# A change to a kernel

A Trainium2 kernel in raw Bass. Each change is traced through the code before it is run; then its result is given, and at the end why.

## The inputs

From the reference program:

~~~python
D_MODEL = 1024
BATCH = 1
SEQ = 256
DEPTH = 2
NORM_EPS = 1e-6
CONV_WIDTH = 4
DN_HEADS = 4
DN_HEAD_DIM = 128
DN_WIDTH = DN_HEADS * DN_HEAD_DIM
DN_CHUNK = 64
MB_HEADS = 4
MB_HEAD_DIM = 128
MB_WIDTH = MB_HEADS * MB_HEAD_DIM
MB_BLOCK = 256
MB_TOP_K = 3
MB_QUERY_BLOCK = 16
MB_SCALE = MB_HEAD_DIM ** -0.5
ROPE_THETA = 500000.0
ROPE_DIMS = MB_HEAD_DIM // 4
LRU_WIDTH = 512
LRU_GROUPS = 8
LRU_GROUP_DIM = LRU_WIDTH // LRU_GROUPS
LRU_C = 8.0
N_BRANCH = 3
FFN_HIDDEN = -(-8 * D_MODEL // (3 * 256)) * 256
IN_SPLIT_WIDTHS = (DN_WIDTH, DN_WIDTH, DN_WIDTH, DN_WIDTH, DN_HEADS, DN_HEADS,
                   MB_WIDTH, MB_WIDTH, MB_WIDTH, LRU_WIDTH, LRU_WIDTH, N_BRANCH * D_MODEL)
IN_COLS = sum(IN_SPLIT_WIDTHS)
kernel_name = 'hybrid_deltanet_moba_rglru_block'
~~~

The reference program's inputs, by name, type and shape:

~~~text
x: float32 [1, 256, 1024]
norm_mix: float32 [2, 1024]
w_in: float32 [2, 1024, 7688]
b_gate: float32 [2, 3072]
dn_conv: float32 [2, 4, 1536]
dn_a_log: float32 [2, 4]
dn_dt_bias: float32 [2, 4]
dn_norm: float32 [2, 128]
dn_out: float32 [2, 512, 1024]
mb_out: float32 [2, 512, 1024]
lru_conv_w: float32 [2, 4, 512]
lru_conv_b: float32 [2, 512]
lru_w_r: float32 [2, 8, 64, 64]
lru_b_r: float32 [2, 512]
lru_w_i: float32 [2, 8, 64, 64]
lru_b_i: float32 [2, 512]
lru_lambda: float32 [2, 512]
lru_out: float32 [2, 512, 1024]
w_o: float32 [2, 1024, 1024]
norm_ffn: float32 [2, 1024]
ffn_in: float32 [2, 1024, 5632]
ffn_down: float32 [2, 2816, 1024]
norm_final: float32 [1024]
~~~

## The kernel

This version passes the check below. Parts that the changes do not touch are left out, as marked.

~~~python
from contextlib import ExitStack
import numpy as np
import concourse.bass as bass
from concourse import mybir
F32 = mybir.dt.float32
F32R = mybir.dt.float32r
I32 = mybir.dt.int32
ALU = mybir.AluOpType
ACT = mybir.ActivationFunctionType
AX = mybir.AxisListType.X
P = 128
D = 1024
T = 256
L = 2
# ... lines 15 to 17 left out
TAPS = 4
EPS = 1e-6
FFN = 2816
KT = D // P
HALF = 1024
C_IN = 30
C_Y = 6
C_WO = 4
PAIRS = FFN // 256
C_FFN = 3 * PAIRS
CH = C_IN + C_Y + C_WO + C_FFN
NH = 2 * CH
FFN0 = C_IN + C_Y + C_WO
# ... lines 31 to 33 left out
MV0 = 26
CONVS, LX = (2, 3, 0, 1, 4, 5), (12, 13)
# ... lines 36 to 39 left out
TQ, TK, TV, TMQ, TMK, TMV, TLX, TLY, TZ, TG = 0, 4, 8, 12, 16, 20, 24, 28, 32, 36
NT = 60
OFF = {}
def _place(names):
    at = 0
    for name, n in names:
        OFF[name] = at
        at += n
    return at
NPAR = _place([("conv", 16 * TAPS), ("convb", 4), ("br", 4), ("bi", 4), ("lam", 4),
# ... lines 50 to 56 stand in the diff
NCON = _at
class Signal:
    def __init__(self, sem, name, known):
        self.sem, self.name = sem, name
        self.marks = known.get(name, {})
        self.n, self.new, self.layer = 0, {}, -1
    def up(self, step=None, layer=None):
        self.n += 1
        if step is not None:
            self.mark(step, layer)
        return self.sem, 1
    def mark(self, step, layer=None):
        self.new[self.layer if layer is None else layer, step] = self.n
    def at(self, layer, step):
# ... lines 71 to 77 stand in the diff
            return ctx.enter_context(nc.sbuf_tensor(name, shape, dt))
        def sem(name):
            return ctx.enter_context(nc.semaphore(name))
        raw = sb("raw", [P, RING, HALF])
        whi = sb("whi", [P, RING, HALF], F32R)
        wlo = sb("wlo", [P, RING, HALF], F32R)
        x = sb("x", [P, 2, D])
        ahi = sb("ahi", [P, KT, T], F32R)
        alo = sb("alo", [P, KT, T], F32R)
        proj = sb("proj", [P, NT, T])
# ... lines 88 to 96 stand in the diff
        Rm = sb("Rm", [P, 8, SUB])
        inv = sb("inv", [P, 8, P])
        attnT = sb("attnT", [P, 8, P])
        Vb = sb("Vb", [P, 8, HD])
        Kend = sb("Kend", [P, HEADS, HD])
        small = sb("small", [P, 308])
        wab = sb("wab", [P, KT, 16], F32R)
# ... lines 104 to 112 stand in the diff
        AC = Signal(sem("scalar_done"), "ac", known)
        PO = Signal(sem("gpsimd_done"), "po", known)
        signals = (PE, DV, AC, PO)
        block = ctx.enter_context(nc.Block())
        def c_(name, n=None, p=slice(0, P)):
            return con[p, CON[name]:CON[name] + n]
        def p_(name, i=0, n=1, p=slice(0, P)):
            return par[p, OFF[name] + i:OFF[name] + i + n]
        sm = {}
        at = 0
# ... lines 123 to 130 left out
        def tiles(t, n, p=slice(0, P)):
            return proj[p, t:t + n, :]
        def flat(ap):
            return ap.rearrange("p a b -> p (a b)")
# ... lines 135 to 140 left out
        def each(ap, n):
            return ap.unsqueeze(2).broadcast_to([ap.shape[0], ap.shape[1], n])
        ROT, AB, E1, NC, N01, CM, XM = 48, 44, 36, 40, 42, 44, 46
        SQJ, XS = 52, 36
        PR, PT, VTOK = 48, 54, 8
# ... lines 146 to 148 left out
        JUNK, FINAL, XW = 44, TZ, 8
        lower, upper = slice(0, 64), slice(64, 128)
        halves = ((0, lower), (1, upper))
        def b3(i, g):
            return bank[i][:, :].rearrange("p (g c) -> p g c", g=g)
# ... lines 154 to 164 left out
        TH, HID = 0, 4
# ... lines 166 to 178 left out
            return bank[FM.index(c) % 2]
        def in_copied(c):
            if c in CONVS:
                return DV, ("conv", CONVS.index(c))
# ... lines 183 to 190 stand in the diff
        def _(sp):
            def load(m):
# ... lines 193 to 203 stand in the diff
            sp.dma_start(con[:, :], consts).then_inc(loaded_con, 16)
            load(4)
            for l in range(L):
                if l:
                    sp.wait_ge(*AC.at(l - 1, ("in", 29)))
                    sp.wait_ge(*DV.at(l - 1, ("mixed", 3)))
                sp.dma_start(par[:, :], params[l]).then_inc(loaded_par, 16)
                for k in range(NH):
                    if l * NH + k + RING < NM:
                        load(l * NH + k + RING)
# ... lines 214 to 221 stand in the diff
        def _(pe):
            def products(dst, wcol, m, hi, lo, first, last):
                pe.matmul(dst, whi_of(m)[:, wcol], hi, start=first, stop=False, skip_group_check=True)
                pe.matmul(dst, whi_of(m)[:, wcol], lo, start=False, stop=False, skip_group_check=True)
                return pe.matmul(dst, wlo_of(m)[:, wcol], hi, start=False, stop=last, skip_group_check=True)
            def wait_split(l, k):
                pe.wait_ge(*DV.at("w", ("lo", l * NH + k)))
            def cols(j):
                return slice(j * P, (j + 1) * P)
            def by_output(l, k, dst, start_kt):
                for i in range(4):
                    kt = start_kt + i
# ... lines 234 to 237 left out
            def y_half(l, k, base):
                c = k // 2 - C_IN
                br = c % 3
                for i in range(2):
                    kt = (k % 2) * 2 + i
# ... lines 243 to 247 left out
            def by_tokens(l, k, hi, lo, first):
                m = l * NH + k
                for t in range(2):
                    tok = slice(t * P, (t + 1) * P)
# ... lines 252 to 257 left out
            def by_tokens_last(l, k, hi, lo, between):
                for t in range(2):
                    tok = slice(t * P, (t + 1) * P)
# ... lines 261 to 273 left out
            def gate_up_first(l, k, q, between):
                for t in range(2):
                    tok = slice(t * P, (t + 1) * P)
                    for h in range(2):
                        m = l * NH + k - 1 + h
                        for n in range(2):
                            kt, col = 2 * (q - 1 + h) + n, slice(n * 512, (n + 1) * 512)
                            pe.wait_ge(*DV.at(l, ("ffn", "lo", t, kt)))
# ... lines 282 to 295 left out
            def gate_up(l, k, j, q):
                m = l * NH + k
                for t in range(2):
                    tok = slice(t * P, (t + 1) * P)
# ... lines 300 to 302 left out
                    for n in range(2):
                        kt, col = 2 * q + n, slice(n * 512, (n + 1) * 512)
# ... lines 305 to 312 left out
                else:
                    PE.mark(("bulk", k))
            def turn_hidden(l, j):
                for t in range(2):
# ... lines 317 to 336 stand in the diff
                m, tok = l * NH + k, slice(t * P, (t + 1) * P)
                for n in range(2):
                    kt, col = 2 * q + n, slice(n * 512, (n + 1) * 512)
                    if k < 4:
                        pe.wait_ge(*DV.at(l, ("mix", "lo", t, kt)))
                    pe.matmul(dst, ahi[:, kt, tok], whi_of(m)[:, col], start=kt == 0, stop=False, skip_group_check=True)
                    pe.matmul(dst, ahi[:, kt, tok], wlo_of(m)[:, col], start=False, stop=False, skip_group_check=True)
                    ins = pe.matmul(dst, alo[:, kt, tok], whi_of(m)[:, col], start=False, stop=kt == KT - 1, skip_group_check=True)
# ... lines 345 to 366 left out
                if q < 3:
                    ins.then_inc(*PE.up(("bulk", k)))
                else:
                    PE.mark(("bulk", k))
# ... lines 371 to 391 stand in the diff
                    pe.wait_ge(*DV.at(l, "gcol"))
                    pe.wait_ge(*DV.at(l, ("zs", 1)))
                    for g in range(8):
                        ins = turn(4, g, sm["gcol"][:, g:g + 1].broadcast_to([P, P]))
# ... lines 396 to 408 left out
                if k == 15:
                    pe.wait_ge(*AC.at(l, "dif"))
                    for g in range(8):
                        h, m = divmod(g, 2)
                        tok = proj[:, TK + h, m * P:(m + 1) * P]
                        ins = exact(b3(4 + g // 4, 4)[:, g % 4, :], tok, tok)
                    ins.then_inc(*PE.up("kk"))
                if k == 21:
                    pe.wait_ge(*AC.at(l, "kend"))
                    for g in range(8):
                        h, m = divmod(g, 2)
# ... lines 420 to 426 stand in the diff
                        h, m = divmod(g, 2)
                        ins = turn(2, g, proj[:, TV + h, m * P:(m + 1) * P])
                    ins.then_inc(*PE.up("vT"))
# ... lines 430 to 453 left out
                if k == 31:
# ... lines 455 to 457 left out
                    for h in range(HEADS):
                        exact(b3(6, 4)[:, h, :], proj[:, TMQ + h, 0:P], proj[:, TMK + h, 0:P])
                        ins = exact(bank[2 + h // 2][:, (h % 2) * T:(h % 2 + 1) * T], proj[:, TMQ + h, P:T], proj[:, TMK + h, :])
                    ins.then_inc(*PE.up("scores"))
                if k == 35:
                    pe.wait_ge(*DV.at(l, "probs"))
# ... lines 464 to 470 stand in the diff
                    vt, pt = wide(VTOK, 4), wide(PT, 6)
                    for h in range(HEADS):
                        d0 = bank[2 + h // 2][:, (h % 2) * T:(h % 2) * T + P]
                        d1 = bank[2 + h // 2][:, (h % 2) * T + P:(h % 2 + 1) * T]
                        exact(d0, vt[:, h, :], pt[:, h, :])
                        exact(d1, vt[:, h, :], pt[:, 4 + 2 * h, :], True, False)
                        ins = exact(d1, vt[:, 4 + h, :], pt[:, 5 + 2 * h, :], False, True)
# ... lines 478 to 523 left out
                        for m in range(2):
                            ins = turn(6, 2 * h + m, wide(OZ, 4)[:, 4 * m + h, :])
                    ins.then_inc(*PE.up("oT"))
# ... lines 527 to 536 stand in the diff
                        if k == 0:
                            z_tokens(l)
                        side(l, k)
                        continue
                    wait_split(l, k)
                    if MV0 <= k < MV0 + 4:
# ... lines 543 to 598 left out
        def _(act):
            def hi(m):
                act.wait_ge(*landed(m))
                if m >= RING:
                    act.wait_ge(*PE.at((m - RING) // NH, ("bulk", (m - RING) % NH)))
                act.copy(whi_of(m), raw_of(m)).then_inc(*AC.up(("hi", m), "w"))
            def square(l, t, c):
                act.activation(flat(tiles(JUNK + 4 * t + 2 * c, 2)), x[:, t, c * 512:(c + 1) * 512], ACT.Square,
                               accum_out=sm["s4"][:, 2 * t + c:2 * t + c + 1]).then_inc(*AC.up(("sq4", t, c)))
            def x_round(l, step, nidx, t, kts):
                tok = slice(t * P, (t + 1) * P)
# ... lines 610 to 624 stand in the diff
                hi(l * NH + AHEAD - 1 if l else 0)
                x_scaled(l, 0)
                x_round(l, "mix", 2 * l, 0, (0, 1))
                if l == 0:
                    hi(1)
                x_round(l, "mix", 2 * l, 0, (2, 3, 4, 5))
                if l == 0:
                    hi(2)
# ... lines 633 to 639 stand in the diff
                if l == 0:
                    hi(3)
                x_scaled(l, 1)
                x_round(l, "mix", 2 * l, 1, range(KT))
            def ffn_norm(l):
                for t in range(2):
                    x_round(l, "ffn", 2 * l + 1, t, range(KT))
                for t in range(2):
                    squares("ffn", t)
            def wab_hi(l):
                if l == 0:
                    act.wait_ge(loaded_ab, 16)
                act.copy(wab[:, :, 0:8], rab[:, l, :, :]).then_inc(*AC.up("wabh"))
# ... lines 653 to 655 left out
            def taps(l, k):
                if k in CONV_AT:
# ... lines 658 to 661 left out
                    for i in range(2):
                        act.activation(tmp[:, c % 2, i * T:(i + 1) * T], in_bank(CONVS[c])[:, i * T:(i + 1) * T], ACT.Copy,
                                       scale=p_("conv", TAPS * (2 * CONVS[c] + i) + 3)).then_inc(*AC.up(("tap", c)))
                if k in (AT[12] + 2, AT[13] + 2):
# ... lines 666 to 669 left out
                    for i in range(2):
                        t = 2 * (c - 12) + i
                        act.activation(proj[:, XC + t, :], in_bank(c)[:, i * T:(i + 1) * T], ACT.Identity, bias=p_("convb", t),
                                       scale=p_("conv", TAPS * (12 + t) + 3)).then_inc(*AC.up(("xtap", c - 12)))
            def side(l, k):
                if k == 0:
                    wab_hi(l)
                if k == 3:
                    act.wait_ge(loaded_par, l * 16 + 16)
                    act.activation(sm["anex"], p_("alog", 0, 4), ACT.Exp).then_inc(*AC.up("anex"))
                if k == 5:
                    act.wait_ge(*DV.at(l, "aabs"))
                    act.activation(sm["e"], sm["vabs"], ACT.Exp, scale=-1.0).then_inc(*AC.up())
                    act.activation(sm["bcol"], sm["bcol"], ACT.Tanh, scale=0.5).then_inc(*AC.up("aexp"))
                if k - 1 in CONV_AT:
                    c = CONV_AT.index(k - 1)
                    act.wait_ge(*DV.at(l, ("conv", c)))
                    act.activation(tmq[:, :], tmp[:, c % 2, :], ACT.Tanh, scale=0.5).then_inc(*AC.up(("tanh", c)))
                if k == 12:
                    act.wait_ge(*PE.at(l, "gbc"))
                    for g in range(8):
                        act.activation(wide(E1, 4)[:, g, :], b3(4 + g // 4, 4)[:, g % 4, :], ACT.Identity, bias=sm["gneg"][:, g:g + 1]).then_inc(*AC.up("dif"))
                    act.activation(sm["egc"], sm["gcol"], ACT.Exp).then_inc(*AC.up())
                if k == 13:
                    act.wait_ge(*PO.at(l, "causal"))
# ... lines 695 to 702 left out
                if k == 16:
                    act.wait_ge(*DV.at(l, "decay"))
                    for h in range(HEADS):
                        act.activation(Kend[:, h, :], b3(6 + h // 2, 4)[:, 2 * h % 4, :], ACT.Copy, scale=wide(E1, 4)[:, 2 * h, P - 1:P]).then_inc(*AC.up("kend"))
                if 20 <= k <= 29 and k % 2 == 0:
                    act.wait_ge(*PE.at(l, ("X", (k - 20) // 2)))
                    act.copy(mat(XM), b3(4, 8)).then_inc(*AC.up(("xcopy", (k - 20) // 2)))
                if k == 30:
                    act.wait_ge(*PE.at(l, "XN"))
                    act.copy(mat(XM)[upper, :, :], b3(4, 8)[upper, :, :]).then_inc(*AC.up("xn"))
# ... lines 713 to 719 stand in the diff
                        act.activation(Vb[:, g, :], b3(2 + g // 4, 4)[:, g % 4, :], ACT.Copy, scale=sm["vsc"][:, g:g + 1]).then_inc(*AC.up("vb"))
                if k in (AT[6] + 2, AT[7] + 2, AT[8] + 2, AT[9] + 2, AT[14] + 2, AT[15] + 2):
# ... lines 722 to 728 stand in the diff
                if k == 33:
                    act.wait_ge(*DV.at(l, "rowmax"))
                    pr = flat(tiles(PR, 6))
                    for g in range(8):
                        a, b = (g * P, g * P + P) if g < 4 else (512 + (g - 4) * T, 512 + (g - 3) * T)
                        act.activation(pr[:, a:b], pr[:, a:b], ACT.Exp, bias=sm["mx"][:, g:g + 1], scale=HD ** -0.5,
                                       accum_out=sm["rs"][:, g:g + 1]).then_inc(*AC.up())
                    AC.mark("exp")
                if k == 32:
                    act.wait_ge(*PE.at(l, ("vn", 0)))
                    act.copy(flat(tiles(VN0, 2)), bank[7][:, :]).then_inc(*AC.up(("vn", 0)))
                if k == 36:
                    act.wait_ge(*PE.at(l, "pT"))
                    for i in range(3):
                        act.copy(flat(tiles(PT + 2 * i, 2)), bank[(2, 3, 5)[i]][:, :]).then_inc(*AC.up("pcopy"))
                if k == 38:
                    act.wait_ge(*PE.at(l, "pv"))
                    for i in range(2):
                        act.copy(flat(bhi[:, 4 + 2 * i:6 + 2 * i, :]), bank[2 + i][:, :]).then_inc(*AC.up())
                    AC.mark("mbhi")
                if k == 4:
                    for t in range(2):
                        act.wait_ge(*PE.at(l, ("z", t)))
                        act.activation(flat(tiles(ZT + 2 * t, 2)), bank[4 + t][:, :], ACT.Tanh, scale=0.5).then_inc(*AC.up(("tz", t)))
                if k == 37:
                    act.wait_ge(*PE.at(l, ("vn", 1)))
                    act.copy(flat(tiles(VN1, 2)), bank[7][:, :]).then_inc(*AC.up(("vn", 1)))
                if k in (41, 43):
                    w, dst, bias = ("wi", TI, "bih") if k == 41 else ("wr", TR, "brh")
                    act.wait_ge(*PE.at(l, w))
                    for t in range(4):
                        act.activation(proj[:, dst + t, :], bank[2 + t // 2][:, (t % 2) * T:(t % 2 + 1) * T], ACT.Tanh,
                                       bias=sm[bias][:, t:t + 1], scale=0.5).then_inc(*AC.up())
# ... lines 762 to 770 left out
                if k == 44:
                    act.wait_ge(*AC.last())
                    for t in range(4):
                        act.activation(proj[:, A0 + t, :], proj[:, TR + t, :], ACT.Exp,
                                       bias=sm["sp4n"][:, t:t + 1], scale=sm["sp4n"][:, t:t + 1]).then_inc(*AC.up())
                if k == 45:
                    act.wait_ge(*AC.last())
                    for t in range(4):
                        act.activation(proj[:, TR + t, :], proj[:, TR + t, :], ACT.Tanh,
                                       bias=sm["sp2"][:, t:t + 1], scale=sm["sp2"][:, t:t + 1]).then_inc(*AC.up())
                    AC.mark("a0")
                if k == 43:
                    act.wait_ge(*PE.at(l, "oT"))
                    for i in range(2):
                        act.activation(flat(bhi[:, 2 * i:2 * i + 2, :]), bank[6 + i][:, :], ACT.Copy, scale=sm["nwh"]).then_inc(*AC.up(("dnhi", i)))
# ... lines 786 to 791 left out
                if k == 53:
                    act.wait_ge(*DV.at(l, "gelu_in"))
                    act.activation(tiles(TI, 4), tiles(TI, 4), ACT.Tanh, scale=float(np.sqrt(2 / np.pi))).then_inc(*AC.up("gelu_t"))
                if k == 56:
                    act.wait_ge(*DV.at(l, "lru_f"))
                    act.activation(bhi[:, 8:12, :], tiles(TI, 4), ACT.Copy, scale=0.25).then_inc(*AC.up("lruhi"))
                c = (k - 2) // 2
                if k % 2 == 0 and 18 <= c <= 29:
                    act.wait_ge(*PE.at(l, ("bulk", k - 1)))
                    for i in range(2):
                        t = 2 * c + i
                        act.activation(proj[:, t, :], in_bank(c)[:, i * T:(i + 1) * T], ACT.Tanh, bias=sm["bgh"][:, t - TG:t - TG + 1],
                                       scale=0.5).then_inc(*AC.up())
                    AC.mark(("in", c))
                if 66 <= k <= 72 and (k - 66) % 6 == 0:
                    for f in range(2):
                        i = 2 * ((k - 66) // 6) + f
                        act.wait_ge(*DV.at(l, ("mixf", i)))
                        act.activation(ahi[:, 2 * i:2 * i + 2, :], tiles(MIX + 2 * i, 2), ACT.Copy, scale=0.5).then_inc(*AC.up(("mixhi", i)))
                if k == 2 * FFN0:
                    ffn_norm(l)
                for j in range(PAIRS):
                    if k == 2 * FFN0 + ffn_done(j):
                        if j == 0:
                            act.wait_ge(*DV.at(l, "scales"))
                        for t in range(2):
                            act.wait_ge(*PE.at(l, ("gu", j, t)))
                            act.activation(proj[:, TH + 2 * (j % 2) + t, :], gu_bank(j, t)[:, 0:256], ACT.Tanh,
                                           scale=sm["hr"][:, t:t + 1]).then_inc(*AC.up(("ftanh", j, t)))
                    if k == 2 * FFN0 + ffn_turned(j):
                        act.wait_ge(*PE.at(l, ("hT", j)))
                        act.copy(flat(bhi[:, 2 * (j % 2):2 * (j % 2) + 2, :]), bank[3][:, :]).then_inc(*AC.up(("hidhi", j)))
            AC.layer = 0
            for l in range(L):
                AC.layer = l
                mix_norm(l)
                for k in range(NH):
                    if k == 2 * FFN0:
                        side(l, k)
                    taps(l, k)
                    if l * NH + k + AHEAD < NM and k != NH - 1:
                        hi(l * NH + k + AHEAD)
                    if k != 2 * FFN0:
# ... lines 835 to 847 stand in the diff
                ins.then_inc(*DV.up(name))
                return DV.n
            def settle(back=0):
                dv.wait_ge(*DV.last(back))
            def lo(m):
                dv.wait_ge(*AC.at("w", ("hi", m)))
# ... lines 854 to 868 left out
                step(dv.tensor_tensor(wab[:, :, 8:16], rab[:, l, :, :], wab[:, :, 0:8], ALU.subtract), "wab")
# ... lines 870 to 888 left out
            def conv(l, srcs, dsts, ws, done):
                for s in (1, 2, 3):
                    for i in range(2):
                        if s > 1:
                            settle(1)
                        step(dv.scalar_tensor_tensor(out=dsts[i][:, s:T], in0=srcs[i][:, 0:T - s], scalar=par[:, ws[i] + 3 - s:ws[i] + 4 - s],
                                                     in1=dsts[i][:, s:T], op0=ALU.mult, op1=ALU.add), done)
            def x_add(l, step_name, k, t, c):
                dv.wait_ge(*PE.at(l - 1 if step_name == "mix" else l, ("acc", k, t, c)))
                cols = slice(c * 512, (c + 1) * 512)
                step(dv.tensor_tensor(x[:, t, cols], bank[4 + 2 * t + c][:, :], x[:, t, cols], ALU.add), (step_name, "x", t, c))
            def x_split(l, name, nidx, t, kts):
                tok = slice(t * P, (t + 1) * P)
# ... lines 902 to 932 stand in the diff
                        x_add(l, "mix", NH - 1, t, c)
                add(0, 0)
                add(0, 1)
                root(l, 0)
# ... lines 937 to 944 left out
                x_split(l, "mix", 2 * l, 0, (2, 3, 4, 5))
                if l == 0:
                    lo(2)
                x_split(l, "mix", 2 * l, 0, (6, 7))
                root(l, 1)
                x_scaled(l, 1)
# ... lines 951 to 976 stand in the diff
            def side(l, k):
                if k == 0:
                    wab_lo(l)
                if k == 5:
                    dv.wait_ge(loaded_par, l * 16 + 16)
                    step(dv.tensor_scalar(sm["v"][:, 0:4], p_("lam", 0, 4), -1.0, None, ALU.mult))
                    step(dv.tensor_scalar(sm["brh"], p_("br", 0, 4), 0.5, None, ALU.mult))
                    step(dv.tensor_scalar(sm["bih"], p_("bi", 0, 4), 0.5, None, ALU.mult))
                    step(dv.tensor_scalar(sm["bgh"], p_("bg", 0, 24), 0.5, None, ALU.mult))
# ... lines 986 to 1000 stand in the diff
                    step(dv.tensor_tensor(sm["vabs"], sm["v"], sm["s"], ALU.max), "aabs")
                if k == 7:
                    dv.wait_ge(*AC.at(l, "aexp"))
# ... lines 1004 to 1060 left out
                    step(dv.tensor_tensor(Rm[:, :, :], over(c_("eye", SUB), 8), Rm[:, :, :], ALU.subtract))
# ... lines 1062 to 1131 left out
                    step(dv.tensor_tensor(r, r, over(c_("cos", 256, slice(0, 32)), 4), ALU.mult))
# ... lines 1133 to 1135 left out
                    step(dv.tensor_tensor(s, s, over(c_("sin", 256, slice(0, 32)), 4), ALU.mult), ("cossin", k == 25))
# ... lines 1137 to 1140 left out
                if k == 32:
                    dv.wait_ge(*PE.at(l, "scores"))
                    pr = flat(tiles(PR, 6))
                    p0 = pr[:, 0:512].rearrange("p (h k) -> p h k", h=4)
                    step(dv.tensor_tensor(p0, b3(6, 4), over(c_("causal", 128), 4), ALU.add))
# ... lines 1146 to 1149 left out
                        step(dv.tensor_tensor(p1[:, :, P:T], s1[:, :, P:T], over(c_("causal", 128), 2), ALU.add), "masked")
                if k == 33:
                    pr = flat(tiles(PR, 6))
# ... lines 1153 to 1158 left out
                if k == 34:
# ... lines 1160 to 1162 left out
                    pr = flat(tiles(PR, 6))
# ... lines 1164 to 1241 left out
                for j in range(PAIRS):
                    if k == 2 * FFN0 + ffn_done(j):
                        for t in range(2):
# ... lines 1245 to 1248 left out
                            step(dv.scalar_tensor_tensor(out=proj[:, HID + 2 * (j % 2) + t, :], in0=th, scalar=sm["s2r"][:, t:t + 1],
                                                         in1=gu_bank(j, t)[:, 256:512], op0=ALU.mult, op1=ALU.mult), ("hid", j, t))
                    if k == 2 * FFN0 + ffn_turned(j):
                        b = slice(2 * (j % 2), 2 * (j % 2) + 2)
                        dv.wait_ge(*AC.at(l, ("hidhi", j)))
                        step(dv.tensor_tensor(flat(blo[:, b, :]), bank[3][:, :], flat(bhi[:, b, :]).bitcast(F32), ALU.subtract), ("hidden", j))
            HSM = UU
# ... lines 1256 to 1263 stand in the diff
                mix_update(l)
                for k in range(NH):
                    if k == 2 * FFN0 + 2:
                        rnorm(l, "ffn")
                        settle()
                        step(dv.tensor_scalar(sm["hr"], sm["nr"], 0.5, None, ALU.mult))
                        step(dv.scalar_tensor_tensor(out=sm["s2r"], in0=sm["nr"], scalar=0.5, in1=sm["nr"], op0=ALU.mult, op1=ALU.mult), "scales")
# ... lines 1271 to 1273 left out
                    for m in ((k - 1, k) if k == 2 * FFN0 else (k,)):
                        if l * NH + m + AHEAD < NM:
                            lo(l * NH + m + AHEAD)
            DV.layer = L
            last_update()
        @block.gpsimd
        def _(po):
            for l in range(L):
# ... lines 1282 to 1287 stand in the diff
def _constants():
    con = np.zeros((P, NCON), np.float32)
    def put(name, a):
# ... lines 1291 to 1297 stand in the diff
    cos, sin = np.cos(ang).astype(np.float32), np.sin(ang).astype(np.float32)
    put("cos", np.concatenate([cos, cos], 0))
    put("sin", np.concatenate([-sin, sin], 0))
    put("tri", (q[:, None] <= q[None, :]).astype(np.float32))
    i = np.arange(P)[:, None] % SUB
    j = np.arange(SUB)[None, :]
    put("eye", (i == j).astype(np.float32))
# ... lines 1305 to 1309 left out
def kernel(x, norm_mix, w_in, b_gate, dn_conv, dn_a_log, dn_dt_bias, dn_norm, dn_out, mb_out,
# ... lines 1311 to 1314 left out
    A = np.asarray
# ... lines 1316 to 1336 left out
    def put(name, a):
        par[:, :a.shape[1], OFF[name]:OFF[name] + a.shape[2]] = a
# ... lines 1339 to 1354 left out
                par[:, 64 * g:64 * g + 64, OFF[name] + P * t + 64 * g:OFF[name] + P * t + 64 * g + 64] = w[:, t, g]
    nm, nf = tiled(norm_mix, KT), tiled(norm_ffn, KT)
    norms = np.concatenate([w[l] for l in range(L) for w in (nm, nf)], 1)
    final = np.broadcast_to(A(norm_final)[None, :], (P, D))
# ... lines 1359 to 1366 stand in the diff
        nc = bacc.Bacc("TRN2", target_bir_lowering=False, num_devices=1)
        args = [nc.dram_tensor(n, a.shape, mybir.dt.from_np(a.dtype), kind="ExternalInput").ap() for n, a in arrays.items()]
        o = nc.dram_tensor("out_dram", (P, 2, D), F32, kind="ExternalOutput").ap()
        known = build(nc, *args, o, known)
    r = run_bass_kernel_spmd(nc, [arrays], core_ids=[0])
    y = np.asarray(r.results[0]["out_dram"])
    return np.ascontiguousarray(y.transpose(1, 0, 2)).reshape(1, T, D)
~~~

## The check

Each version is built for the chip and then run in the instruction-level simulator with its race detector on. The run must end, and the outputs must be finite and agree with the reference within bounds. A version can fail by a data race, a semaphore race, a deadlock, NaN or inf, wrong values, a read of memory that it has not written, or a refusal by the build. The simulator fills memory that was never written with NaN and refuses most reads of bytes that still belong to an earlier tile. The race detector takes semaphore waits and drains, with what follows from them, as order. Queue order serves between TensorE's matmuls and transposes, except in the row-tile case below; on another engine it does not order a compute instruction's write after an earlier compute instruction's read, whatever the distance. It also counts as data races, when nothing orders them, two engines on one PSUM bank and 32-partition quadrant, reads included; two matmuls from different row tiles of one tiling mode into one bank and quadrant; and two Pool instructions in which different Q7 cores both read or both write the same 16 partitions, the cores being counted from each operand's start partition. A wait on an engine's compute instruction covers its earlier compute instructions. Most reads of SBUF or PSUM bytes last written under another tensor's name are refused, padding included.

## Change 1, to the kernel above

~~~diff
--- before.py
+++ after.py
@@ -50,7 +50,7 @@
                ("dnorm", 1), ("bg", 24), ("alog", 4), ("dtb", 4), ("wr", 512), ("wi", 512)])
 CON = {}
 _at = 0
-for _n, _k in [("causal", 128), ("fold", 8), ("cos", 256), ("sin", 256), ("tri", 128), ("eye", 64),
+for _n, _k in [("causal", 128), ("cos", 256), ("sin", 256), ("tri", 128), ("eye", 64),
                ("up1", 64), ("up2", 64), ("up4", 64), ("up8", 64), ("up16", 64), ("up32", 64)]:
     CON[_n] = _at
     _at += _k
@@ -71,7 +71,7 @@
         return self.sem, self.marks.get((layer, step), 1)
     def last(self, back=0):
         return self.sem, self.n - back
-def build(nc, wstream, params, consts, norms, final, x_in, ident_in, ab_in, out, known):
+def build(nc, wstream, params, consts, final, x_in, unit_in, ab_in, out, known):
     ctx = ExitStack()
     with ctx:
         def sb(name, shape, dt=F32):
@@ -88,9 +88,9 @@
         bhi = sb("bhi", [P, 12, T], F32R)
         blo = sb("blo", [P, 12, T], F32R)
         con = sb("con", [P, NCON])
-        ident = sb("ident", [P, P])
+        unit = sb("unit", [P, P + 2 * L * KT])
+        ident, nrm = unit[:, 0:P], unit[:, P:P + 2 * L * KT]
         par = sb("par", [P, NPAR])
-        nrm = sb("nrm", [P, 2 * L * KT])
         tmp = sb("tmp", [P, 2, 2 * T])
         tmq = sb("tmq", [P, 2 * T])
         Tm = sb("Tm", [P, 8, SUB])
@@ -104,9 +104,9 @@
         rab = sb("rab", [P, L, KT, 8])
         bank = [ctx.enter_context(nc.psum_tensor(f"bank{i}", [P, 512], F32)) for i in range(8)]
         loaded_raw = [sem(f"loaded_raw{i}") for i in range(RING)]
-        loaded_x = [sem(f"loaded_x{i}") for i in range(2)]
-        loaded_final, loaded_ident = sem("loaded_final"), sem("loaded_ident")
-        loaded_con, loaded_nrm, loaded_par, loaded_ab = (sem(n) for n in ("loaded_con", "loaded_nrm", "loaded_par", "loaded_ab"))
+        loaded_x = [sem(f"loaded_x{i}") for i in range(3)]
+        loaded_final, loaded_unit = sem("loaded_final"), sem("loaded_unit")
+        loaded_con, loaded_par, loaded_ab = (sem(n) for n in ("loaded_con", "loaded_par", "loaded_ab"))
         stored = sem("stored")
         PE = Signal(sem("tensor_done"), "pe", known)
         DV = Signal(sem("vector_done"), "dv", known)
@@ -183,8 +183,8 @@
             if c in LX:
                 return DV, ("xc", LX.index(c))
             return AC, ("in", c)
-        def xt_of(kt):
-            return bank[kt // 2][:, (kt % 2) * T:(kt % 2 + 1) * T]
+        def xt_of(kt, t):
+            return bank[2 * t + kt // 4][:, (kt % 4) * P:(kt % 4 + 1) * P]
         def landed(m):
             return loaded_raw[m % RING], 16 * (m // RING + 1)
         @block.sync
@@ -193,11 +193,11 @@
                 if m >= RING:
                     sp.wait_ge(*DV.at("w", ("lo", m - RING)))
                 sp.dma_start(raw_of(m), wstream[m // 2, :, (m % 2) * HALF:(m % 2 + 1) * HALF]).then_inc(loaded_raw[m % RING], 16)
-            sp.dma_start(x[:, 0, :], x_in[:, 0, :]).then_inc(loaded_x[0], 16)
-            sp.dma_start(ident[:, :], ident_in).then_inc(loaded_ident, 16)
-            sp.dma_start(nrm[:, :], norms).then_inc(loaded_nrm, 16)
+            for c in range(2):
+                sp.dma_start(x[:, 0, c * 512:(c + 1) * 512], x_in[:, 0, c * 512:(c + 1) * 512]).then_inc(loaded_x[c], 16)
             load(0)
-            sp.dma_start(x[:, 1, :], x_in[:, 1, :]).then_inc(loaded_x[1], 16)
+            sp.dma_start(unit[:, :], unit_in).then_inc(loaded_unit, 16)
+            sp.dma_start(x[:, 1, :], x_in[:, 1, :]).then_inc(loaded_x[2], 16)
             for m in range(1, 4):
                 load(m)
             sp.dma_start(rab[:, :, :, :], ab_in).then_inc(loaded_ab, 16)
@@ -214,8 +214,11 @@
                     if l == L - 1 and k == 2 * FFN0:
                         sp.wait_ge(*DV.at(l, ("mixed", 3)))
                         sp.dma_start(flat(tiles(FINAL, 4)), final).then_inc(loaded_final, 16)
-            for t, c in ((0, 0), (1, 0), (1, 1), (0, 1)):
-                sp.wait_ge(*(DV.at(L, ("out", t)) if c else AC.at(L, ("out", t))))
+            for t, c in ((0, 0), (0, 1), (1, 1), (1, 0)):
+                if t and c:
+                    sp.wait_ge(*DV.at(L, "out"))
+                else:
+                    sp.wait_ge(*AC.at(L, ("out", t, c)))
                 sp.dma_start(out[:, t, c * 512:(c + 1) * 512], x[:, t, c * 512:(c + 1) * 512]).then_inc(stored, 16)
             sp.wait_ge(stored, 64)
         @block.tensor
@@ -317,20 +320,20 @@
                     pe.wait_ge(*DV.at(l, ("hid", j, t)))
                     for f in range(2):
                         ins = pe.transpose(bank[3][:, f * T + t * P:f * T + (t + 1) * P],
-                                           proj[:, HID + 2 * (j % 2) + t, f * P:(f + 1) * P], ident[:, :])
+                                           proj[:, HID + 2 * (j % 2) + t, f * P:(f + 1) * P], ident)
                 ins.then_inc(*PE.up(("hT", j)))
             def x_transpose(l, step, t):
                 for c in range(2):
                     if step == "ffn":
                         pe.wait_ge(*DV.at(l, ("ffn", "x", t, c)))
                     elif c == 0:
+                        pe.wait_ge(*DV.at(l, ("xs", t)))
+                    else:
                         pe.wait_ge(*AC.at(l, ("xs", t)))
-                    else:
-                        pe.wait_ge(*DV.at(l, ("xs", t)))
                     for kt in range(4 * c, 4 * c + 4):
                         col = slice(kt * P, (kt + 1) * P)
                         src = x[:, t, col] if step == "ffn" else flat(tiles(XS + 4 * t, 4))[:, col]
-                        ins = pe.transpose(xt_of(kt)[:, t * P:(t + 1) * P], src, ident[:, :])
+                        ins = pe.transpose(xt_of(kt, t), src, ident)
                         if kt % 2:
                             ins.then_inc(*PE.up((step, "xT", t, kt // 2)))
             def token_half(l, k, q, t, dst):
@@ -371,21 +374,19 @@
             def exact(dst, lhsT, rhs, start=True, stop=True):
                 return pe.matmul(dst, lhsT, rhs, start=start, stop=stop, skip_group_check=True)
             def turn(b, j, src):
-                return pe.transpose(b3(b + j // 4, 4)[:, j % 4, :], src, ident[:, :])
+                return pe.transpose(b3(b + j // 4, 4)[:, j % 4, :], src, ident)
             def side(l, k):
                 if k == 3:
                     pe.wait_ge(*DV.at(l, "wab"))
-                    for kt in range(KT):
-                        pe.matmul(bank[3][0:16, 0:T], wab[:, kt, :], ahi[:, kt, :], start=kt == 0, stop=False, skip_group_check=True)
-                        ins = pe.matmul(bank[3][0:8, 0:T], wab[:, kt, 0:8], alo[:, kt, :], start=False, stop=kt == KT - 1, skip_group_check=True)
+                    for t in range(2):
+                        tok = slice(t * P, (t + 1) * P)
+                        for kt in range(KT):
+                            pe.matmul(bank[3][:, 16 * t:16 * t + 16], ahi[:, kt, tok], wab[:, kt, :], start=kt == 0, stop=False, skip_group_check=True)
+                            ins = pe.matmul(bank[3][:, 16 * t:16 * t + 8], alo[:, kt, tok], wab[:, kt, 0:8], start=False, stop=kt == KT - 1,
+                                            skip_group_check=True)
                     ins.then_inc(*PE.up("ab"))
-                if k == 4:
+                if k == 10:
                     pe.wait_ge(loaded_con, 16)
-                    pe.wait_ge(*DV.at(l, "abrows"))
-                    for m in range(2):
-                        ins = exact(bank[3][:, T + 8 * m:T + 8 * m + 8], proj[0:16, AB, m * P:(m + 1) * P], c_("fold", 8, slice(0, 16)))
-                    ins.then_inc(*PE.up("abT"))
-                if k == 10:
                     pe.wait_ge(*DV.at(l, "grow"))
                     exact(bank[3][:, 0:8], c_("tri", P), sm["g"]).then_inc(*PE.up("gcum"))
                 if k == 11:
@@ -420,7 +421,7 @@
                         tok = slice(m * P, (m + 1) * P)
                         ins = exact(b3(6 + g // 4, 4)[:, g % 4, :], proj[:, TK + h, tok], proj[:, TQ + h, tok])
                     ins.then_inc(*PE.up("qk"))
-                if k == 28:
+                if k == 29:
                     pe.wait_ge(*AC.at(l, "ssq"))
                     pe.wait_ge(*DV.at(l, ("silu", 5)))
                     for g in range(8):
@@ -464,7 +465,7 @@
                     pe.wait_ge(*AC.at(l, "state"))
                     pr = flat(tiles(PR, 6))
                     for g in range(12):
-                        ins = pe.transpose(b3((2, 3, 5)[g // 4], 4)[:, g % 4, :], pr[:, g * P:(g + 1) * P], ident[:, :])
+                        ins = pe.transpose(b3((2, 3, 5)[g // 4], 4)[:, g % 4, :], pr[:, g * P:(g + 1) * P], ident)
                     ins.then_inc(*PE.up("pT"))
                 if k == 37:
                     pe.wait_ge(*AC.at(l, "pcopy"))
@@ -527,10 +528,15 @@
             pe.wait_ge(*DV.at(0, "zeros"))
             for i in range(6):
                 exact(bank[7][:, :], tmp[:, 0, 0:P], tmp[:, 0, :])
-            pe.wait_ge(loaded_ident, 16)
+            pe.wait_ge(loaded_unit, 16)
             for l in range(L):
                 PE.layer = l
+                if l:
+                    for i in range(6):
+                        exact(bank[3][:, 0:P], ident, ident)
                 x_transpose(l, "mix", 0)
+                for i in range(2):
+                    exact(bank[4][:, 0:P], ident, ident)
                 for k in range(NH):
                     c, half = divmod(k, 2)
                     if k < 4:
@@ -610,15 +616,15 @@
                 for kt in kts:
                     if kt % 2 == 0:
                         act.wait_ge(*PE.at(l, (step, "xT", t, kt // 2)))
-                    act.activation(ahi[:, kt, tok], xt_of(kt)[:, tok], ACT.Copy,
+                    act.activation(ahi[:, kt, tok], xt_of(kt, t), ACT.Copy,
                                    scale=nrm[:, nidx * KT + kt:nidx * KT + kt + 1]).then_inc(*AC.up((step, "hi", t, kt // 2)))
             def x_scaled(l, t):
                 act.wait_ge(*DV.at(l, ("mix", "nr", t)))
-                act.activation(flat(tiles(XS + 4 * t, 2)), x[:, t, 0:512], ACT.Copy, scale=sm["nr"][:, t:t + 1]).then_inc(*AC.up(("xs", t)))
+                act.activation(flat(tiles(XS + 4 * t + 2, 2)), x[:, t, 512:D], ACT.Copy, scale=sm["nr"][:, t:t + 1]).then_inc(*AC.up(("xs", t)))
             def mix_norm(l):
                 for c in range(2):
                     if l == 0:
-                        act.wait_ge(loaded_x[0], 16)
+                        act.wait_ge(loaded_x[c], 16)
                     else:
                         act.wait_ge(*DV.at(l, ("mix", "x", 0, c)))
                     square(l, 0, c)
@@ -633,7 +639,7 @@
                 x_round(l, "mix", 2 * l, 0, (6, 7))
                 for c in range(2):
                     if l == 0:
-                        act.wait_ge(loaded_x[1], 16)
+                        act.wait_ge(loaded_x[2], 16)
                     else:
                         act.wait_ge(*DV.at(l, ("mix", "x", 1, c)))
                     square(l, 1, c)
@@ -713,7 +719,7 @@
                 if k == 33:
                     act.wait_ge(*PE.at(l, "state"))
                     act.copy(flat(tiles(S1, 2)), bank[5][:, :]).then_inc(*AC.up("state"))
-                if k == 29:
+                if k == 30:
                     act.wait_ge(*PE.at(l, "vT"))
                     act.wait_ge(*DV.at(l, "vsc"))
                     for g in range(8):
@@ -722,7 +728,7 @@
                     c = CHUNK[k // 2 - 1]
                     act.wait_ge(*PE.at(l, ("bulk", k - 1)))
                     act.copy(flat(tiles(2 * c, 2)), in_bank(c)[:, :]).then_inc(*AC.up(("in", c)))
-                if k == MV0 + 4:
+                if k == MV0 + 5:
                     for t in range(2):
                         act.wait_ge(*PE.at(l, ("mv", t)))
                         act.copy(flat(tiles(VTOK + 2 * t, 2)), bank[6 + t][:, :]).then_inc(*AC.up(("mv", t)))
@@ -835,13 +841,20 @@
                         side(l, k)
             AC.layer = L
             for t in range(2):
-                for c in (range(2), (1, 0))[t]:
+                for c in range(2):
                     act.wait_ge(*DV.at(L, ("mix", "x", t, c)))
                     square(L, t, c)
-                act.wait_ge(*DV.at(L, ("mix", "nr", t)))
-                act.wait_ge(*DV.at(L, ("xw", t)))
-                act.activation(x[:, t, 0:512], flat(tiles(XW + 2 * t, 2)), ACT.Copy,
-                               scale=sm["nr"][:, t:t + 1]).then_inc(*AC.up(("out", t)))
+            def scaled_out(t, c):
+                act.activation(x[:, t, c * 512:(c + 1) * 512], flat(tiles(XW + 4 * t + 2 * c, 2)), ACT.Copy,
+                               scale=sm["nr"][:, t:t + 1]).then_inc(*AC.up(("out", t, c)))
+            act.wait_ge(*DV.at(L, ("mix", "nr", 0)))
+            act.wait_ge(*DV.at(L, "xw"))
+            scaled_out(0, 0)
+            act.wait_ge(*PO.at(L, ("xw", 0, 1)))
+            scaled_out(0, 1)
+            act.wait_ge(*DV.at(L, ("mix", "nr", 1)))
+            act.wait_ge(*PO.at(L, ("xw", 1, 0)))
+            scaled_out(1, 0)
         @block.vector
         def _(dv):
             def step(ins, name=None):
@@ -902,31 +915,40 @@
                 for kt in kts:
                     if kt % 2 == 0:
                         dv.wait_ge(*AC.at(l, (name, "hi", t, kt // 2)))
-                    step(dv.scalar_tensor_tensor(out=alo[:, kt, tok], in0=xt_of(kt)[:, tok], scalar=nrm[:, nidx * KT + kt:nidx * KT + kt + 1],
+                    step(dv.scalar_tensor_tensor(out=alo[:, kt, tok], in0=xt_of(kt, t), scalar=nrm[:, nidx * KT + kt:nidx * KT + kt + 1],
                                                  in1=ahi[:, kt, tok].bitcast(F32), op0=ALU.mult, op1=ALU.subtract), (name, "lo", t, kt))
             def ffn_update(l):
-                for t in range(2):
-                    for c in range(2):
-                        x_add(l, "ffn", 2 * FFN0 - 1, t, c)
-                    x_split(l, "ffn", 2 * l + 1, t, range(KT))
-            def root(l, t, order=(0, 1)):
+                x_add(l, "ffn", 2 * FFN0 - 1, 0, 0)
+                x_add(l, "ffn", 2 * FFN0 - 1, 0, 1)
+                x_split(l, "ffn", 2 * l + 1, 0, (0, 1))
+                x_add(l, "ffn", 2 * FFN0 - 1, 1, 0)
+                x_add(l, "ffn", 2 * FFN0 - 1, 1, 1)
+                x_split(l, "ffn", 2 * l + 1, 0, range(2, KT))
+                x_split(l, "ffn", 2 * l + 1, 1, range(KT))
+            def root_first(l, t):
                 y, w, u = (sm[n][:, t:t + 1] for n in ("nr", "wn", "un"))
-                a, b = (sm["s4"][:, 2 * t + c:2 * t + c + 1] for c in order)
-                dv.wait_ge(*AC.at(l, ("sq4", t, order[0])))
+                a, b = (sm["s4"][:, 2 * t + c:2 * t + c + 1] for c in range(2))
+                dv.wait_ge(*AC.at(l, ("sq4", t, 0)))
                 step(dv.tensor_scalar(u, a, 1.0 / D, EPS, ALU.mult, ALU.add))
                 settle()
-                dv.wait_ge(*AC.at(l, ("sq4", t, order[1])))
+                dv.wait_ge(*AC.at(l, ("sq4", t, 1)))
                 step(dv.scalar_tensor_tensor(out=w, in0=b, scalar=1.0 / D, in1=u, op0=ALU.mult, op1=ALU.add))
                 settle()
                 step(dv.tensor_scalar(y.bitcast(I32), w.bitcast(I32), -0.5, float(0x5F3759DF), ALU.mult, ALU.add))
-                for three in (3.0, 12.0, 768.0):
-                    settle()
-                    step(dv.scalar_tensor_tensor(out=u, in0=y, scalar=w, in1=y, op0=ALU.mult, op1=ALU.mult))
-                    settle()
-                    step(dv.scalar_tensor_tensor(out=y, in0=u, scalar=-three, in1=y, op0=ALU.add, op1=ALU.mult), ("mix", "nr", t))
+                root_step(l, t, 3.0)
+            def root_step(l, t, three):
+                y, w, u = (sm[n][:, t:t + 1] for n in ("nr", "wn", "un"))
+                settle()
+                step(dv.scalar_tensor_tensor(out=u, in0=y, scalar=w, in1=y, op0=ALU.mult, op1=ALU.mult))
+                settle()
+                step(dv.scalar_tensor_tensor(out=y, in0=u, scalar=-three, in1=y, op0=ALU.add, op1=ALU.mult), ("mix", "nr", t))
+            def root(l, t):
+                root_first(l, t)
+                root_step(l, t, 12.0)
+                root_step(l, t, 768.0)
             def x_scaled(l, t):
                 settle()
-                step(dv.tensor_scalar(flat(tiles(XS + 4 * t + 2, 2)), x[:, t, 512:D], sm["nr"][:, t:t + 1], None, ALU.mult), ("xs", t))
+                step(dv.tensor_scalar(flat(tiles(XS + 4 * t, 2)), x[:, t, 0:512], sm["nr"][:, t:t + 1], None, ALU.mult), ("xs", t))
             def mix_update(l):
                 def add(t, c):
                     if l:
@@ -951,26 +973,21 @@
                 lo(l * NH + AHEAD - 1)
                 x_split(l, "mix", 2 * l, 1, range(KT))
             def last_update():
-                def weigh(t):
-                    step(dv.tensor_tensor(flat(tiles(XW + 2 * t, 2)), x[:, t, 0:512], flat(tiles(FINAL, 4))[:, 0:512], ALU.mult), ("xw", t))
-                def weighed(t):
-                    dv.wait_ge(*DV.at(L, ("mix", "nr", t)))
-                    step(dv.scalar_tensor_tensor(out=x[:, t, 512:D], in0=x[:, t, 512:D], scalar=sm["nr"][:, t:t + 1],
-                                                 in1=flat(tiles(FINAL, 4))[:, 512:D], op0=ALU.mult, op1=ALU.mult), ("out", t))
                 dv.wait_ge(loaded_final, 16)
                 step(dv.tensor_scalar(tiles(FINAL, 4), tiles(FINAL, 4), ROOT, None, ALU.mult), "final")
                 x_add(L, "mix", NH - 1, 0, 0)
                 x_add(L, "mix", NH - 1, 0, 1)
                 dv.wait_ge(*DV.at(L, ("mix", "x", 0, 0)))
-                weigh(0)
-                root(L, 0)
+                step(dv.tensor_tensor(flat(tiles(XW, 2)), x[:, 0, 0:512], flat(tiles(FINAL, 4))[:, 0:512], ALU.mult), "xw")
+                root_first(L, 0)
+                x_add(L, "mix", NH - 1, 1, 0)
                 x_add(L, "mix", NH - 1, 1, 1)
-                x_add(L, "mix", NH - 1, 1, 0)
+                root_step(L, 0, 12.0)
+                root_step(L, 0, 768.0)
+                root(L, 1)
                 settle()
-                weigh(1)
-                root(L, 1, (1, 0))
-                weighed(1)
-                weighed(0)
+                step(dv.scalar_tensor_tensor(out=x[:, 1, 512:D], in0=x[:, 1, 512:D], scalar=sm["nr"][:, 1:2],
+                                             in1=flat(tiles(FINAL, 4))[:, 512:D], op0=ALU.mult, op1=ALU.mult), "out")
             def rnorm(l, name):
                 dv.wait_ge(*AC.at(l, (name, "sq", 1)))
                 rsqrt(l, sm["ss"], sm["nr"], 2, 1.0 / D, EPS, (name, "nr"))
@@ -986,15 +1003,18 @@
                     step(dv.tensor_scalar(sm["nwh"], p_("dnorm"), 0.5, None, ALU.mult))
                     dv.wait_ge(*AC.at(l, "anex"))
                     step(dv.tensor_scalar(sm["anex"], sm["anex"], -1.0, None, ALU.mult))
-                if k == 4:
+                if k == 5:
                     dv.wait_ge(*PE.at(l, "ab"))
-                    step(dv.tensor_copy(proj[0:16, AB, :], bank[3][0:16, 0:T]), "abrows")
-                if k == 5:
-                    dv.wait_ge(*PE.at(l, "abT"))
-                    ab = bank[3][:, T:T + 16].rearrange("p (m j h) -> p j h m", m=2, j=2)
+                    ab = bank[3][:, 0:32].rearrange("p (m i j h) -> p i j h m", m=2, i=2, j=2)
                     az, bz = (a.rearrange("p (h m) -> p h m", m=2) for a in (sm["v"][:, 4:12], sm["bcol"]))
-                    step(dv.tensor_copy(bz, ab[:, 1]))
-                    step(dv.tensor_tensor(az, ab[:, 0], each(p_("dtb", 0, 4), 2), ALU.add))
+                    step(dv.tensor_copy(az, ab[:, 1, 0]))
+                    step(dv.tensor_copy(bz, ab[:, 1, 1]))
+                    settle(1)
+                    step(dv.tensor_tensor(az, ab[:, 0, 0], az, ALU.add))
+                    settle(1)
+                    step(dv.tensor_tensor(bz, ab[:, 0, 1], bz, ALU.add))
+                    settle(1)
+                    step(dv.tensor_tensor(az, az, each(p_("dtb", 0, 4), 2), ALU.add))
                     settle()
                     step(dv.tensor_scalar(sm["s"], sm["v"], -1.0, None, ALU.mult))
                     settle()
@@ -1256,8 +1276,8 @@
             DV.layer = 0
             step(dv.memset(tmp[:, 0, :], 0.0), "zeros")
             step(dv.memset(inv[upper, :, 0:SUB], 0.0))
-            dv.wait_ge(loaded_nrm, 16)
-            mixw = nrm[:, :].rearrange("p (l s k) -> p l s k", l=L, s=2)[:, :, 0, :]
+            dv.wait_ge(loaded_unit, 16)
+            mixw = nrm.rearrange("p (l s k) -> p l s k", l=L, s=2)[:, :, 0, :]
             step(dv.tensor_scalar(mixw, mixw, ROOT, None, ALU.mult), "norms")
             for l in range(L):
                 DV.layer = l
@@ -1282,6 +1302,12 @@
                 PO.layer = l
                 po.wait_ge(*AC.at(l, "dif"))
                 po.affine_select(wide(E1, 4), wide(E1, 4), [[0, 8], [1, P]], ALU.is_ge, -1e4, base=0, channel_multiplier=-1).then_inc(*PO.up("causal"))
+            PO.layer = L
+            po.wait_ge(*DV.at(L, "final"))
+            for t, c in ((0, 1), (1, 0)):
+                cols = slice(c * 512, (c + 1) * 512)
+                po.wait_ge(*DV.at(L, ("mix", "x", t, c)))
+                po.tensor_tensor(flat(tiles(XW + 4 * t + 2 * c, 2)), x[:, t, cols], flat(tiles(FINAL, 4))[:, cols], ALU.mult).then_inc(*PO.up(("xw", t, c)))
         return {s.name: s.new for s in signals}
 def _columns(w):
     return np.concatenate([w[:, :, 0:1536], w[:, :, 2056:4616], w[:, :, 1536:2048], w[:, :, 4616:]], axis=2)
@@ -1291,7 +1317,6 @@
         con[:a.shape[0], CON[name]:CON[name] + a.shape[1]] = a
     q = np.arange(P)
     put("causal", np.where(q[None, :] <= q[:, None], 0.0, -1e30).astype(np.float32))
-    put("fold", np.tile(np.eye(8, dtype=np.float32), (2, 1)))
     half = HD // 8
     inv = (np.float32(500000.0) ** (-np.arange(half, dtype=np.float32) / np.float32(half))).astype(np.float32)
     ang = (np.arange(T, dtype=np.float32)[None, :] * inv[:, None]).astype(np.float32)
@@ -1359,8 +1384,8 @@
     ab = win[:, :, 2048:2056].reshape(L, KT, P, 8).transpose(2, 0, 1, 3)
     xs = A(x).reshape(2, P, D).transpose(1, 0, 2)
     arrays = {"stream_dram": stream, "params_dram": par, "consts_dram": _constants(),
-              "norms_dram": np.ascontiguousarray(norms), "final_dram": np.ascontiguousarray(final),
-              "x_dram": np.ascontiguousarray(xs), "ident_dram": np.eye(P, dtype=np.float32),
+              "final_dram": np.ascontiguousarray(final),
+              "x_dram": np.ascontiguousarray(xs), "unit_dram": np.concatenate([np.eye(P, dtype=np.float32), norms], 1),
               "ab_dram": np.ascontiguousarray(ab)}
     known = {}
     for _ in range(3):
~~~

### Trace

1. Hunks in order.
- `CON`: `fold` is dropped, and offsets follow by name.
- `build` takes `unit_in`; `ident` and `nrm` become views of `unit` [128, 160].
- Semaphores: three `loaded_x`, one `loaded_unit`.
- `xt_of(kt, t)`: bank `2t + kt//4`, columns `(kt%4)*128`. Before: bank `kt//2`.
- SP: x tile 0 in two DMAs, the `unit` load, new store waits.
- PE: `ident` view; `xs` waits swapped; "ab" token-major into `bank[3][:, 0:32]`; "abT" removed; `loaded_con` wait at k=10; "vT" 28 to 29; filler matmuls into `bank[3]` and `bank[4]`.
- ACT: `x_round` source; `x_scaled` takes the upper half; "vb" 29 to 30; "mv" copy one step later; new tail.
- DVE: `x_split` source; `ffn_update` reordered; `root` split; `x_scaled` lower half; new `last_update`; "ab" fold at k=5; `loaded_unit`.
- Pool: two products into `XW` tiles. Host: `unit_dram`.

2. Loads. `unit_dram` is 128 + 32 columns and `nrm` is `2*L*KT` = 32, which agree. Each new DMA has its own semaphore, waited at 16. ACT waits `loaded_x[0]`, `[1]`, `[2]`. DVE reads `x[:, t, 0:512]` after `root`, which waits on `sq4`, behind those loads. ACT reads `nrm` after "xT", which follows ("xs", t), issued on DVE after "norms". Closed by that chain.

3. New bank map. For t=0, kt 0-3 go to bank 0 and kt 4-7 to bank 1; t=1 uses banks 2 and 3. Before, each pair kt = 2j, 2j+1 had its own bank j. The signals are unchanged and still per pair:
- PE: `if kt % 2: ins.then_inc(*PE.up((step, "xT", t, kt // 2)))`
- ACT: `if kt % 2 == 0: act.wait_ge(*PE.at(l, (step, "xT", t, kt // 2)))`
- DVE: `if kt % 2 == 0: dv.wait_ge(*AC.at(l, (name, "hi", t, kt // 2)))`

The Trainium skill, page "PSUM — Partial Sum Buffer", states that two engines on one bank and quadrant collide even at different addresses, reads against reads included. All these accesses span 128 partitions.

4. PE against ACT, layer 0, t=0, c=0. PE waits `DV ("xs", 0)` once, then issues kt = 0, 1, 2, 3 into `bank[0]` columns 0, 128, 256, 384 with no further wait. kt=1 raises ("mix","xT",0,0). ACT runs `x_round(l, "mix", 0, 0, (0, 1))`: it waits that mark and reads `bank[0][:, 0:128]` and `[:, 128:256]`.
Does anything order those reads after the writes of kt=2 and 3? The mark sits on kt=1 and covers only earlier instructions. ACT's other waits are on loads and DVE "nr", none behind PE kt=2. Does PE wait for ACT between kt=1 and kt=2? The loop has no wait there. A TensorE write and a ScalarE read of bank 0 are unordered.

5. Mark values. Could an inflated mark hide step 4? `up` does `self.n += 1` and records `self.n` under (layer, step). The key includes `kt // 2`, so pair 0 and pair 1 have distinct values, n and n+1, once `known` settles over three builds. ACT waits on n. The conflict stands.

6. ACT against DVE, same bank. ("hi", t, 0) is overwritten by kt=1, so DVE's wait at kt=0 covers ACT's kt 0 and 1. DVE then reads `xt_of(0, 0)` and `xt_of(1, 0)` in bank 0, while ACT goes on to `x_round(..., (2, 3, 4, 5))` and reads kt 2 and 3 in bank 0. Between them ACT runs `hi(1)`, which waits only on `landed(1)` since 1 < RING. No DVE wait intervenes. The call for (0, 1) in `mix_update` lies in left-out lines 937 to 944, but `ffn_update` prints the same call, `x_split(l, "ffn", ..., 0, (0, 1))`, against `x_round(l, "ffn", ..., t, range(KT))`, which has only PE waits. A second conflict, read against read. It repeats for kt 4-7 in bank 1 and for t=1 in banks 2 and 3.

7. Fillers. `exact(bank[4][:, 0:P], ident, ident)` follows `x_transpose(l, "mix", 0)`. For l=1, DVE's add of bank 4 (t=0, c=0) precedes ("xs", 0), which PE waited on; ordered. `bank[3]` fillers at l=1 have no wait of their own. The last readers of bank 3 are "hidhi" and "hidden" of the final pair; the down projection presumably waits on "hidden", but those lines are left out.

8. "ab". Output [128, 16] at columns 16t, stationary `ahi[:, kt, tok]`, moving `wab[:, kt, :]`, both F32R. The t=1 `start` clears the bank's bits after the t=0 group has finished and leaves its data. For kt=0 the `alo` matmul adds onto columns just set. The view `p (m i j h)` gives 2·2·2·4 = 32 columns: i=0 is hi·hi + lo·hi, i=1 is hi·lo. DVE order: az copy, bz copy, `settle(1)` covers az copy, az add, `settle(1)` covers bz copy, bz add, `settle(1)` covers az add. Each op has one PSUM input. Bank 3 now also holds t=1, kt 4-7; PE waits "wab", which `side(l, 0)` issues after `mix_update`'s last `x_split`, so those reads are covered.

9. Removed waits. `loaded_con` moves from k=4 to k=10 on PE, before `c_("tri")`. DVE's uses of `con` relied on it through "abT"; `eye` comes after k=7, among left-out lines, so whether a PE mark behind k=10 covers it cannot be read here. The moved steps "vT", "vb" and "mv" touch banks 2, 3, 6, 7, whose next writers' waits are partly left out.

10. Tail. `XW` = 8, tiles 8-9 (DVE "xw"), 10-11 and 12-13 (Pool); `FINAL` = 32-35; `JUNK` 44-51: disjoint. Pool operands are all SBUF, and its two instructions start at partition 0, so each core keeps its partitions. ACT's write of `x[:, 0, 0:512]` follows "nr" 0 (behind its own squares through `sq4`) and "xw". `scaled_out(0, 1)` and `(1, 0)` wait for Pool's reads of x. DVE's "out" write follows `root(L, 1)`, which waited `sq4` (1, 1). `root_first(L, 0)` waits only for t=0 squares, and ACT's t=1 squares wait on adds issued right after, so no cycle forms. The mark ("mix","nr",0) ends on the 768 step. Stores wait ("out",0,0), ("out",0,1), DV "out", ("out",1,0), all of which are raised; four stores give 64.

11. Weighing. Steps 7 and 9 are open only through unseen lines and come later. Steps 4 and 6 rest on printed lines, do not depend on the schedule, and occur in the first norm of layer 0. The first expected report is the TensorE transpose of kt=2 into `bank[0]` against ACT's read of `xt_of(0, 0)`, a PSUM bank conflict. The forecast is a data race.

Verdict before the run: it fails with a data race (chance of passing: 4 in 100).

### Result

The version failed with a data race.

~~~text
PsumBankConflict: PSUM bank conflict (core 0): Activation READ(bank0) and the earlier PE WRITE(bank0) both use PSUM bank 0, partitions 0-31, and nothing orders them: the earlier instruction is PE instruction #10 and engine Activation is only synchronized with PE instructions through #8.
Prior Instruction I-666 :  PE Matmult out=[dt.float32@bank0_set+384:[[512, 128], [1, 128]]] in=[dt.float32@unit_set:[[160, 128], [1, 128]], dt.float32@proj_set+9600:[[15360, 128], [1, 128]]] start_tensor_calc=True stop_tensor_calc=True is_transpose=True tile_size=(128, 128) tile_position=(0, 0)  update:S[tensor_done]++1
Current Instruction I-7161 : ACT Activation wait:S[tensor_done]>=1 out=[dt.float32r@ahi_set:[[2048, 128], [1, 128]]] in=[dt.float32@bank0_set:[[512, 128], [1, 128]], 0, dt.float32@unit_set+128:[[160, 128], [1, 1]], 0] func=ActivationFunctionType.Copy  update:S[scalar_done]++1
~~~

## Trying a fix

Step 4 found this: PE #10 is the kt=3 transpose, at `bank0_set+384`, while the Activation read's `tensor_done>=1` covers PE only through #8, the kt=1 transpose. Step 6 gives the ACT-DVE twin. Both waits must become per bank, since `xt_of` now packs four kt there.

~~~diff
--- before.py
+++ after.py
@@ -615,6 +615,6 @@
                 tok = slice(t * P, (t + 1) * P)
                 for kt in kts:
-                    if kt % 2 == 0:
-                        act.wait_ge(*PE.at(l, (step, "xT", t, kt // 2)))
+                    if kt % 4 == 0:
+                        act.wait_ge(*PE.at(l, (step, "xT", t, kt // 2 + 1)))
                     act.activation(ahi[:, kt, tok], xt_of(kt, t), ACT.Copy,
                                    scale=nrm[:, nidx * KT + kt:nidx * KT + kt + 1]).then_inc(*AC.up((step, "hi", t, kt // 2)))
@@ -914,6 +914,6 @@
                 tok = slice(t * P, (t + 1) * P)
                 for kt in kts:
-                    if kt % 2 == 0:
-                        dv.wait_ge(*AC.at(l, (name, "hi", t, kt // 2)))
+                    if kt % 4 == 0:
+                        dv.wait_ge(*AC.at(l, (name, "hi", t, kt // 2 + 1)))
                     step(dv.scalar_tensor_tensor(out=alo[:, kt, tok], in0=xt_of(kt, t), scalar=nrm[:, nidx * KT + kt:nidx * KT + kt + 1],
                                                  in1=ahi[:, kt, tok].bitcast(F32), op0=ALU.mult, op1=ALU.subtract), (name, "lo", t, kt))
~~~

ACT now starts a bank after its fourth transpose, and DVE after ACT's fourth read, in both norms and for both t. The calls start banks at kt=0 and 4, so no wait is skipped. PE needs no reply from either between those transposes, and ACT's rounds for t=0 wait for no DVE split, so no cycle shows. The remaining risks are the `loaded_con` cover, the `bank[3]` fillers and the left-out users of the remapped banks. Chance of passing: 84 in 100.

The patched version passed the check.

The run confirms that with the two per-bank waits the reported fault is gone under the check; the ScalarE wait is the one that orders the reported pair. The patched version was not run on a chip. The try's claim that no wait is skipped rests, for the first t=0 split of `mix_update`, on left-out lines 937 to 944. It cures the fault and keeps the new map, with t=0 in banks 0-1 and t=1 in banks 2-3. It gives up ScalarE's overlap with TensorE, and VectorE's with ScalarE, inside one bank. No run tested the VectorE wait alone, so the need for it rests on step 6.

## Why change 1 failed

The rule comes from the check and the Trainium skill's "PSUM — Partial Sum Buffer": two engines may not use one bank and quadrant at once, even on disjoint columns. In the old kernel the same waits sufficed because `bank[kt // 2]` gave each pair its own bank. On a chip an overlap raises `PSUM_COLLISION` and gives colliding readers wrong data by that page; not run.

The trace in hindsight. Step 4 decided it, on the bank map of step 3. Step 11 named "the TensorE transpose of kt=2" as the write; the message names the one of kt=3. Step 6's second conflict was not reported by the failing run; the patched version orders it too. The `mix_update` call for (0, 1) in that step is in left-out lines, but the same conflict stands on printed lines in the t=1 split of `mix_update` and in `ffn_update`. Steps 7 and 9 rested on left-out lines, step 7 with a guess ("presumably waits"). Step 8's "Each op has one PSUM input" is inexact: the last add, of `p_("dtb", 0, 4)`, has none, which keeps its point that no op has two. The patched version keeps the fillers, the `loaded_con` wait at k=10 and the moved "vT", "vb" and "mv" steps, so those doubts close for the simulator.

To carry over. When a change alters how PSUM outputs map to banks, list each bank's writers and readers and check that any two accesses by different engines to one bank and 32-partition quadrant, reads included, are ordered one way or the other, not only the write and the read of the same columns.
